# A change to a kernel

A Trainium2 kernel in raw Bass. Each change is traced through the code before it is run; then its result is given, and at the end why.

## The inputs

From the reference program:

~~~python
D_MODEL = 2048
BATCH = 1
SEQ = 128
DEPTH = 1
DEC_BATCH = 1
DEC_SEQ = 256
PAST_LEN = 128
GRID_W = 64
EPS = 1e-6
F32 = jnp.float32
SSD_HEADS = 16
SSD_HEADDIM = 64
SSD_INNER = SSD_HEADS * SSD_HEADDIM
SSD_GROUPS = 4
D_STATE = 64
CONV_W = 5
CHUNK = 128
XBC_DIM = SSD_INNER + 2 * SSD_GROUPS * D_STATE
N_HEADS = 16
KV_HEADS = 4
HEAD_DIM = 64
ATTN_INNER = N_HEADS * HEAD_DIM
KV_INNER = KV_HEADS * HEAD_DIM
Q_BLOCK = 128
ROPE_THETA = 10000.0
POOL_GROUPS = 4
POOL_INNER = 1024
POOL_GROUP_DIM = POOL_INNER // POOL_GROUPS
POOL_WINDOWS = (2, 4, 8, 16)
N_BRANCHES = 3
N_EXPERTS = 16
N_EXPERT_GROUPS = 4
EXPERTS_PER_GROUP = N_EXPERTS // N_EXPERT_GROUPS
TOP_K = 2
D_FF = 512
IN_SPLITS = (SSD_INNER, XBC_DIM, SSD_HEADS, SSD_HEADS, ATTN_INNER, KV_INNER, KV_INNER, POOL_INNER)
D_IN = SSD_INNER + XBC_DIM + 2 * SSD_HEADS + ATTN_INNER + 2 * KV_INNER + POOL_INNER + N_BRANCHES * D_MODEL
kernel_name = 'hybrid_dit_prefix_step'
~~~

The reference program's inputs, by name, type and shape:

~~~text
x_prompt: float32 [1, 128, 2048]
x_sample: float32 [1, 256, 2048]
cache_k: float32 [1, 1, 128, 4, 64]
cache_v: float32 [1, 1, 128, 4, 64]
state_ssd_fwd: float32 [1, 1, 16, 64, 64]
state_ssd_bwd: float32 [1, 1, 16, 64, 64]
c: float32 [1, 2048]
c_ctx: float32 [2048]
w_ada: float32 [1, 2048, 12288]
b_ada: float32 [1, 12288]
norm_mix: float32 [1, 2048]
norm_ffn: float32 [1, 2048]
w_in: float32 [1, 2048, 11296]
conv_w: float32 [1, 5, 1536]
conv_b: float32 [1, 1536]
a_log: float32 [1, 2, 16]
dt_bias: float32 [1, 2, 16]
d_skip: float32 [1, 16]
ssd_norm: float32 [1, 1024]
q_norm: float32 [1, 64]
k_norm: float32 [1, 64]
pool_w: float32 [1, 4, 256, 256]
pool_scale: float32 [1, 1024]
w_ssd_out: float32 [1, 1024, 2048]
w_attn_out: float32 [1, 1024, 2048]
w_pool_out: float32 [1, 1024, 2048]
w_out: float32 [1, 2048, 2048]
w_router: float32 [2048, 16]
b_router: float32 [16]
w_gate_ff: float32 [1, 16, 2048, 512]
w_up_ff: float32 [1, 16, 2048, 512]
w_down_ff: float32 [1, 16, 512, 2048]
norm_final: float32 [2048]
~~~

## The kernel

This version passes the check below. Parts that the changes do not touch are left out, as marked.

~~~python
import contextlib
import concourse.bass as bass
from concourse import mybir
from concourse.bass import ds
import numpy as np
F32 = mybir.dt.float32
F32R = mybir.dt.float32r
I32 = mybir.dt.int32
ACT = mybir.ActivationFunctionType
ALU = mybir.AluOpType
AX = mybir.AxisListType.X
P = 128
D = 2048
KB = D // P
T_CTX, T_LAT, T_PAST = 128, 256, 128
T = T_CTX + T_LAT
SEG = ((0, T_CTX), (T_CTX, T))
EPS = 1e-6
# ... lines 19 to 21 left out
NCH = T // P
POOL_WINDOWS = (2, 4, 8, 16)
NE, NG = 16, 4
# ... lines 25 to 39 left out
        self.eng, self.sem, self.n = eng, sem, 0
# ... lines 41 to 45 left out
    def chain(self, ins):
        self.did(ins)
        self.wait()
def rsqrt_steps(dve, nc, st, v, y, t):
    st.chain(nc.vector.tensor_scalar(y.bitcast(I32), v.bitcast(I32), 1, None, ALU.logical_shift_right))
    st.chain(nc.vector.tensor_scalar(y.bitcast(I32), y.bitcast(I32), -1.0, float(0x5F3759DF), ALU.mult, ALU.add))
    for _ in range(3):
        st.chain(nc.vector.tensor_tensor(t, y, y, ALU.mult))
        st.chain(nc.vector.scalar_tensor_tensor(out=t, in0=t, scalar=-0.5, in1=v, op0=ALU.mult, op1=ALU.mult))
        st.chain(nc.vector.scalar_tensor_tensor(out=y, in0=t, scalar=1.5, in1=y, op0=ALU.add, op1=ALU.mult))
class Net:
    def __init__(self, nc, io):
        self.nc, self.io = nc, io
        self.at = (nc.sbuf_base + 63) // 32 * 32
        self.top = nc.sbuf_usable_end // 32 * 32
        sb = self.keep
        self.ident = sb("ident", [P, P], F32)
        self.ones = sb("ones", [P, P], F32)
# ... lines 64 to 67 left out
        self.rstd = sb("rstd", [P, T], F32)
        self.rs_v = sb("rs_v", [P, T], F32)
        self.rs_t = sb("rs_t", [P, T], F32)
# ... lines 71 to 78 left out
        self.bank = [nc.alloc_psum_tensor(f"bank{i}", [P, 512], F32) for i in range(8)]
# ... lines 80 to 83 left out
        self.used = nc.alloc_semaphore("tile_used")
        self.ada_used = nc.alloc_semaphore("cond_tile_used")
        self.tile0 = 0
# ... lines 87 to 110 left out
        self.dve_steps.eng = dve
        return self.dve_steps
    def sem(self, name):
        return self.nc.alloc_semaphore(name)
# ... lines 115 to 144 left out
    def pe_tile(self, pe, i, body, t, out, xhi, xlo, k0, blocks, between=None):
# ... lines 146 to 156 left out
    def tiles_done(self, i, body, t):
        return self.own(self.tile(i, body, t)) + 1
# ... lines 159 to 185 left out
    N.folded = p + 1
# ... lines 187 to 222 left out
class Scan(Side):
    STEPS = 30
    def __init__(self, N):
        self.N = N
        S, keep, sem = N.S, N.keep, N.sem
# ... lines 228 to 231 left out
        after, N.at = N.at, S["xs_at"]
        S["hi"] = self.ohi = keep("ssd_out_hi", [P, 8, T], F32R)
        S["lo"] = self.olo = keep("ssd_out_lo", [P, 8, T], F32R)
        N.at = max(N.at, after)
# ... lines 236 to 247 left out
        N.at = csb_at
        self.dv, self.du, self.ds, self.dq, self.dp, self.dr, self.dsp = [
            keep("dt_" + n, [32, T], F32) for n in ("v", "u", "s", "q", "p", "r", "sp")]
        N.at = S["ptl_at"] = csb_at
        S["v"] = keep("v_heads", [P, 2, T], F32)
        N.at = N.merged_at
# ... lines 254 to 272 left out
    MID, END, NEXT = (1, 2), (127, 128), (2, 1)
# ... lines 274 to 306 left out
    def pe(self, pe):
        N, B, nc = self.N, self.N.bank, self.N.nc
# ... lines 309 to 353 left out
        for n, (g, d) in enumerate(self.steps):
# ... lines 355 to 374 left out
            for hh in range(4):
                y = B[5 + hh // 2][64 * (hh % 2):64 * (hh % 2) + 64, :]
                first, nxt = self.MID[d], self.NEXT[d]
# ... lines 378 to 391 left out
        N, B, A = self.N, self.N.bank, self.N.nc.scalar.activation
# ... lines 393 to 451 left out
    def dve(self, dve, st):
        N, B, V = self.N, self.N.bank, self.N.nc.vector
# ... lines 454 to 472 left out
        st.chain(V.scalar_tensor_tensor(out=dp[:, :], in0=dp[:, :], scalar=1.0, in1=ds_[:, :], op0=ALU.add, op1=ALU.mult))
        dve.wait_ge(self.s_v, 1)
        st.chain(V.tensor_scalar(dv[:, :], dv[:, :], 0.0, None, ALU.max))
        V.scalar_tensor_tensor(out=dsp[:, :], in0=dp[:, :], scalar=2.0, in1=dv[:, :], op0=ALU.mult, op1=ALU.add)\
# ... lines 477 to 480 left out
        V.scalar_tensor_tensor(out=cstok[:, :, :], in0=dttok[:, :, :], scalar=-1.0,
                               in1=self.aexp[:, :].unsqueeze(1).to_broadcast([P, NCH, 32]), op0=ALU.mult, op1=ALU.mult)\
# ... lines 483 to 493 left out
        for n, (g, d) in enumerate(self.steps):
# ... lines 495 to 499 left out
            pick = slice(0, 2) if d == 0 else slice(0, 3, 2)
# ... lines 501 to 509 left out
            V.tensor_tensor(xd[:, 0:2, :].rearrange("p c (h q) -> p c h q", h=4),
                            B[7][:, :].rearrange("p (c h q) -> p c h q", c=2, h=4),
                            dttok[:, 0:2, hs].unsqueeze(3).to_broadcast([P, 2, 4, HD]), ALU.mult).then_inc(self.s_xd, 1)
            V.tensor_tensor(xd[:, 2, :].rearrange("p (h q) -> p h q", h=4), B[4][:, 256:512].rearrange("p (h q) -> p h q", h=4),
                            dttok[:, 2, hs].unsqueeze(2).to_broadcast([P, 4, HD]), ALU.mult).then_inc(self.s_xd, 1)
# ... lines 515 to 537 left out
            V.tensor_tensor(ec[rows, :, :], ec[rows, :, :],
                            xs[rows, 10 + gg, T_CTX:T].unsqueeze(1).to_broadcast([64, 4, T_LAT]), ALU.mult).then_inc(self.s_cd, 1)
# ... lines 540 to 542 left out
            V.tensor_tensor(row, row, cbm[:, d:d + 1, :].to_broadcast([P, 4, T]), ALU.mult).then_inc(self.s_m, 1)
# ... lines 544 to 563 left out
def mix_phase(N):
    nc, io, body, chunks, tiles = N.nc, N.io, ADA_BODY, ADA_FIRST, ADA_FIRST * ADA_BODY
    sem = N.sem
# ... lines 567 to 569 left out
    N.cond_sum = N.keep_top("cond_sum", [P, 2], F32)
    xt = N.xt = N.merged
    N.at = N.arena
    S = N.S = {}
    S["z"] = N.keep("ssd_z", [P, 8, T], F32)
    S["xs_at"], N.at = N.at, N.arena
    sq = N.keep("x_squares", [P, 4, T], F32)
# ... lines 577 to 581 left out
    N.at = S["xs_at"] - 4 * (PADW - 4) * 4
    acc = N.keep("conv_sums", [P, 2, PADW - 4], F32)
    th = N.keep("conv_tanh", [P, 2, PADW - 4], F32)
    N.at = S["q_at"]
    wdh = N.keep("w_dt_hi", [P, KB, P], F32R)
    wdl = N.keep("w_dt_lo", [P, KB, P], F32R)
    N.at = S["btok_at"]
# ... lines 589 to 597 left out
    s_zt, scan.s_z = sem("z_tanh"), sem("z_gate")
    loaded, s_tanh, s_padded, s_zero, s_sumsel = [sem("ada_" + n) for n in ("loaded", "tanh", "padded", "zero", "sum_columns")]
    consts_in, x_in = sem("consts_in"), [sem(f"x_in{b}") for b in range(4)]
    s_sq, s_sqsum, s_row, s_fold, s_add = [sem("ada_" + n) for n in ("squares", "sqsum", "row", "fold", "add")]
    s_t, s_mhi, s_mlo = [sem("mix" + n) for n in ("_t", "_hi", "_lo")]
    s_ld, s_pads, s_dhi, s_dlo, s_dt = [sem("sin_" + n) for n in ("loads", "zero", "dthi", "dtlo", "dt")]
    scan.s_mixed, scan.s_dt = s_mlo, s_dt
    s_conv, s_fin, s_xtanh = [sem("sin_" + n) for n in ("conv", "xs", "tanh")]
    N.ada_sems, N.ada0 = (s_row, s_fold, s_add), chunks
    scan.s_fin = s_fin
    N.evac, N.blk0 = sem("block_evacuated"), blocks
    N.gate_read, N.out_read, N.m0 = sem("gate_bank_read"), sem("out_bank_read"), 0
    B = N.bank
    with nc.Block() as block:
        @block.sync
        def _(sp):
# ... lines 614 to 616 left out
            sp.dma_start(N.ident[:, :], io.ident).then_inc(consts_in, 16)
# ... lines 618 to 637 left out
        def _(pool):
            nc.gpsimd.memset(cst[:, :, :], 0.0).then_inc(s_zero, 1)
            nc.gpsimd.memset(N.ones[:, :], 1.0).then_inc(s_zero, 1)
# ... lines 641 to 644 left out
        def _(act):
# ... lines 646 to 658 left out
            for s in range(tiles):
# ... lines 660 to 662 left out
                if 13 <= s < 25 and s % 3 == 1:
                    b = s // 3 - 4
                    act.wait_ge(x_in[b], 16)
                    for h in range(2):
                        if b or h:
                            act.wait_ge(s_sqsum, max(2 * b + h - 1, 0))
                        A(sq[:, 2 * h:2 * h + 2, :], xt[:, 4 * b + 2 * h:4 * b + 2 * h + 2, :], ACT.Square).then_inc(s_sq, 1)
# ... lines 670 to 679 left out
            def evacuate(b):
                act.wait_ge(N.used, 2 * b + 2)
# ... lines 682 to 692 left out
                else:
# ... lines 694 to 696 left out
                    if j == 10:
                        act.wait_ge(scan.s_y, 8)
# ... lines 699 to 714 left out
        def _(dve):
# ... lines 716 to 723 left out
            dve.wait_ge(s_zero, 1)
            V.tensor_scalar(cst[:, :, 0:2], csilu[:, :, :], 0.5, None, ALU.mult).then_inc(s_padded, 1)
            dve.wait_ge(consts_in, 48)
            V.reduce_sum(N.cond_sum[:, :], N.ident[:, :].rearrange("p (j c) -> p c j", j=4)[:, 0:2, :], AX).then_inc(s_sumsel, 1)
# ... lines 728 to 737 left out
            def mix(k):
                if k >= 4:
                    dve.wait_ge(s_mlo, 2 * k - 6)
                for g, (a, b) in enumerate(SEG):
                    V.scalar_tensor_tensor(out=tmp[:, k % 4, a:b], in0=xt[:, k, a:b], scalar=N.mod_a[:, k, g:g + 1],
                                           in1=N.rstd[:, a:b], op0=ALU.mult, op1=ALU.mult).then_inc(s_t, 1)
# ... lines 744 to 804 left out
        def _(pe):
            pe.wait_ge(s_zero, 2)
            pe.wait_ge(s_padded, 1)
            for s in range(tiles):
# ... lines 809 to 817 left out
                if 14 <= s < 26 and s % 3 == 2:
                    b = s // 3 - 4
                    for h in range(2):
                        pe.wait_ge(s_sq, 2 * b + h + 1)
# ... lines 822 to 846 left out
    nc.clear_and_free_semaphores([loaded, s_tanh, s_padded, s_zero, s_sumsel, consts_in, *x_in, s_sq, s_sqsum, s_t, s_mhi, s_mlo,
                                  s_ld, s_pads, s_dhi, s_dlo, s_dt, s_conv, s_fin, s_xtanh, s_zt])
    nc.all_engine_barrier()
def merge_phase(N, ohi, olo, first, name, side=None, lead=0):
    nc, body = N.nc, len(MERGE_ORDER)
# ... lines 852 to 858 left out
    with nc.Block() as block:
# ... lines 860 to 871 left out
        def _(act):
# ... lines 873 to 878 left out
            for i, t, kind, o in slots:
# ... lines 880 to 882 left out
                if o % 3 == 2:
                    m = i * 4 + o // 3
                    act.wait_ge(N.out_read, N.m0 + m + 1)
                    act.wait_ge(N.used, N.own(N.tile(i, body, t)))
# ... lines 887 to 894 left out
        def _(dve):
            st = N.steps(dve)
            beside = side.dve(dve, st)
            def merge(i, t, o):
                m = i * 4 + o // 3
                dve.wait_ge(N.gate_read, N.m0 + m + 2)
                dve.wait_ge(N.used, N.tiles_done(i, body, t))
# ... lines 902 to 964 left out
class Attention(Side):
    def __init__(self, N):
        self.N = N
        S, keep, sem = N.S, N.keep, N.sem
        self.q, self.kf, self.v = S["q"], S["kf"], S["v"]
        N.at = S["ptl_at"]
        self.ptl = keep("probs_t_lat", [P, 2, 3, T_LAT], F32)
        end, N.at = N.at, S["ptl_at"] + 2 * T * 4
        self.sq = keep("head_squares", [P, 2, T], F32)
        N.at = max(N.at, end)
        self.vt = keep("v_tok", [P, 4, 256], F32)
        S["gate_at"], N.at = N.at, N.arena
        at = N.at
        self.sel = keep("head_sel", [P, 10, 32], F32)
        self.selt = keep("head_sel_t", [32, 10, P], F32)
        end, N.at = N.at, at
        self.pr = keep("probs", [P, 4, T], F32)
        N.at = max(N.at, end)
# ... lines 983 to 988 left out
        N.at = S["gate_at"]
        self.s_ld, self.s_sq, self.s_sqs, self.s_rs, self.s_bc, self.s_nrm, self.s_rot, self.s_rope, self.s_vT, self.s_v, \
            self.s_out = [sem("at_" + n) for n in ("loads", "sq", "sqs", "rs", "bc", "nrm", "rot", "rope", "vT", "v", "out")]
        self.s_sc, self.s_mx, self.s_nmx, self.s_exp, self.s_rc, self.s_p, self.s_pt, self.s_pte, self.s_pv, self.s_o = [
            sem("at_" + n) for n in ("scores", "max", "bias", "exp", "rec", "probs", "probsT", "probsT_read", "pv", "o")]
# ... lines 994 to 1000 left out
    def sp(self, sp):
# ... lines 1002 to 1009 left out
        sp.dma_start(io.kout, self.kf[:, :, 0:T_CTX]).then_inc(self.s_out, 16)
        sp.wait_ge(self.s_v, 2)
        sp.dma_start(io.vout, self.vt[:, 0, :]).then_inc(self.s_out, 16)
        for _ in range(20):
            yield
        sp.wait_ge(self.s_out, 32)
        sp.wait_ge(self.s_ld, 128)
    def pe(self, pe):
        N, B, mm, units = self.N, self.N.bank, self.N.nc.tensor.matmul, self.units
# ... lines 1019 to 1026 left out
        for b in range(10):
            pe.wait_ge(self.s_sq, b + 1)
            mm(B[4][0:32, 0:T], self.sel[:, b, :], self.sq[:, b % 2, :], start=(b == 0), stop=(b == 9)).then_inc(self.s_sqs, 1)
# ... lines 1030 to 1034 left out
        for i in range(8):
            if i < 5:
                for b in (2 * i, 2 * i + 1):
                    if b >= 2:
                        pe.wait_ge(self.s_nrm, 2 * b - 2)
                    mm(B[2 + b % 2][:, 0:T], self.selt[:, b, :], N.rstd[0:32, :], start=True, stop=True).then_inc(self.s_bc, 1)
# ... lines 1041 to 1049 left out
        for u in range(U + 3):
# ... lines 1051 to 1072 left out
            if 0 <= w < U and units[w][1] == 2:
                j, _t = units[w]
# ... lines 1075 to 1088 left out
    def act(self, act):
        N, B, A, units = self.N, self.N.bank, self.N.nc.scalar.activation, self.units
        U = len(units)
        for b in range(10):
            if b >= 2:
                act.wait_ge(self.s_sqs, b - 1)
            A(self.sq[:, b % 2, :], self.q[:, b, :] if b < 8 else self.kf[:, b - 8, 0:T], ACT.Square).then_inc(self.s_sq, 1)
# ... lines 1096 to 1128 left out
    def dve(self, dve, st):
        N, B, V, units = self.N, self.N.bank, self.N.nc.vector, self.units
# ... lines 1131 to 1141 left out
        for i in range(7):
# ... lines 1143 to 1148 left out
            if i >= 2:
                for b in (2 * i - 4, 2 * i - 3):
# ... lines 1151 to 1154 left out
                    V.tensor_tensor(x, x, N.rs_t[:, 0:T_LAT], ALU.add).then_inc(self.s_rope, 1)
# ... lines 1156 to 1158 left out
        for u in range(U + 1):
# ... lines 1160 to 1169 left out
            if u < U:
                n = T_CTX if units[u][1] == 0 else T
                for a in range(2):
# ... lines 1173 to 1175 left out
                    V.reduce_max(self.mx[:, c], B[2 + a][:, 0:n], AX).then_inc(self.s_mx, 1)
# ... lines 1177 to 1181 left out
class HeadsSplit(Side):
    def __init__(self, N):
        self.N = N
        N.at = N.arena
        self.s_hi, self.s_lo = N.sem("heads_hi"), N.sem("heads_lo")
    def act(self, act):
        S = self.N.S
# ... lines 1189 to 1191 left out
    def dve(self, dve, st):
        S = self.N.S
# ... lines 1194 to 1201 left out
class Pooling(Side):
    SUMS, PRODUCTS, HIGH, LOW = (4, 8, 12, 16), (7, 11, 15, 18), (8, 12, 16, 19), (9, 13, 17, 19)
    STEPS = 20
    def __init__(self, N):
        self.N = N
        N.at = N.arena
        S = N.S = {}
# ... lines 1209 to 1212 left out
        self.at = (8, 8 + T_CTX + 8)
        self.pad = keep("pool_padded", [P, 2, 2, self.width], F32)
        self.sums = keep("pool_sums", [P, 2, 2, self.width], F32)
# ... lines 1216 to 1219 left out
        self.s_ld, self.s_dif, self.s_mm, self.s_hi, self.s_lo, self.s_zero = [
            N.sem("po_" + n) for n in ("loads", "diff", "mm", "hi", "lo", "zero")]
    def bank(self, i, e):
# ... lines 1223 to 1229 left out
    def pool(self, pool):
        self.N.nc.gpsimd.memset(self.pad[:, :, :, :], 0.0).then_inc(self.s_zero, 1)
    def evacuate(self, act, b, done):
        N, (i, j) = self.N, divmod(b, 2)
        if b == 0:
            act.wait_ge(self.s_zero, 1)
        if i >= 2 and j == 0:
            act.wait_ge(self.s_dif, 2 * i - 2)
        act.wait_ge(N.used, done)
# ... lines 1239 to 1254 left out
        V, N = self.N.nc.vector, self.N
# ... lines 1256 to 1287 left out
    def pe(self, pe):
        for u in range(self.STEPS):
# ... lines 1290 to 1302 left out
            if u == self.STEPS - 1:
                pe.wait_ge(self.s_lo, 2 * NG)
            yield
def split_merged_phase(N):
    nc = N.nc
    s_hi, s_lo, x_in = N.sem("merged_hi"), N.sem("merged_lo"), N.sem("x_again")
# ... lines 1309 to 1328 left out
def rank_steps(st, nc, v, ahead, after, before, rank):
    q = v.shape[1]
    shape = [P, q, 4, 4]
    vi, vj = v.unsqueeze(2).to_broadcast(shape), v.unsqueeze(3).to_broadcast(shape)
    st.did(nc.vector.tensor_tensor(ahead, vi, vj, ALU.is_gt))
    st.chain(nc.vector.tensor_tensor(after, vi, vj, ALU.is_ge))
    st.chain(nc.vector.tensor_tensor(after, after, ahead, ALU.subtract))
    st.chain(nc.vector.tensor_tensor(after, after, before.unsqueeze(1).to_broadcast(shape), ALU.mult))
    st.chain(nc.vector.tensor_tensor(ahead, ahead, after, ALU.add))
    st.chain(nc.vector.reduce_sum(rank, ahead, AX))
FF_ORDER = [(kind, j, u) for kind, j in (
    ("gate", 0), ("up", 0), ("gate", 1), ("down", 0), ("up", 1), ("gate", 2), ("down", 1), ("up", 2), ("gate", 3),
    ("up", 3), ("down", 2), ("down", 3)) for u in range(8)]
# ... lines 1342 to 1350 stand in the diff
        N.at, kept_top, N.top = N.arena, N.top, N.nc.sbuf_usable_end // 32 * 32
        N.gate_w = sb("half_gate_weights", [P, NCH, NE], F32)
        N.slot = sb("slot_in_group", [P, NCH, NG], F32)
        N.most = sb("most_in_group", [P, 1], I32)
        N.iota = sb("slot_numbers", [P, P], F32)
        self.sr = sb("slot_this_round", [P, NCH, NG], F32)
        self.gws = sb("slot_weights", [P, NG, 4], F32)
        self.gcur = sb("slot_weights_now", [P, 4], F32)
        pick_at = N.at
        self.pick = sb("pick", [P, NCH, NG + 2, P], F32R)
        place_at = N.at
        self.place = sb("place", [P, NG + 1, T], F32R)
        after, N.at = N.at, pick_at
        self.turn = sb("ident_and_w_router", [P, KB, P + NE], F32)
        assert N.at <= place_at
        N.at = place_at
# ... lines 1367 to 1369 left out
        assert N.at <= after
        at = N.at = after
        self.xhi, self.xlo = [None, None], [None, None]
        for h in range(2):
            self.xhi[h], self.xlo[h] = sb(f"group_hi{h}", [P, KB, P], F32R), sb(f"group_lo{h}", [P, KB, P], F32R)
        self.th = sb("ff_tanh", [P, 512], F32)
        self.a1 = sb("ff_silu", [P, 512], F32)
        self.act = sb("ff_act", [P, 512], F32)
        self.ahi = [sb(f"ff_act_hi{h}", [P, 512], F32R) for h in range(2)]
        self.alo = [sb(f"ff_act_lo{h}", [P, 512], F32R) for h in range(2)]
        self.yhi, self.ylo = sb("ff_out_hi", [P, D], F32R), sb("ff_out_lo", [P, D], F32R)
# ... lines 1381 to 1386 stand in the diff
        assert N.at <= kept_top
        self.h = sb("h_by_token", [P, 4, 2, P + NE], F32)
        self.rows = sb("shift_turned", [32, P], F32)
        self.br = sb("b_router_sb", [P, NE], F32)
        self.before = sb("index_before", [P, 4, 4], F32)
# ... lines 1392 to 1398 left out
        self.gs, self.gr, self.gb = [sb("group_" + n, [P, NCH, NG], F32) for n in ("score", "rank", "best")]
        self.den = sb("weight_sum", [P, NCH], F32)
        self.cm = sb("most_f", [P, 1], F32)
        assert N.at <= kept_top
# ... lines 1403 to 1412 stand in the diff
    tiles = N.tile0 + iters * body
    ada_end = OUT_ORDER.index(("ada", ADA_BODY - 1))
    own_end = [OUT_ORDER.index(("own", 2 * b + 1)) for b in range(4)]
    s_x, s_sq, s_u, s_acc, s_sum, s_mod = [sem("out_" + n) for n in ("x", "squares", "scaled", "acc", "sums", "mod_a")]
    s_ld, s_bt, s_rows, s_st, s_shift, s_zero, s_turn = [
        sem("out_" + n) for n in ("loads", "shift_tr", "shift_rows", "shift_stored", "shift_here", "zero", "turn")]
    s_cp, s_cs, s_cl = [sem("out_" + n) for n in ("const_parts", "const_sums", "const")]
    s_mm, s_h, s_hh, s_hl, s_lg = [sem("out_" + n) for n in ("turned", "h", "h_hi", "h_lo", "logit_parts")]
    s_lt, s_ex, s_gb, s_cu = [sem("out_" + n) for n in ("logits", "exp", "best", "cumsum")]
# ... lines 1422 to 1429 left out
    with nc.Block() as block:
# ... lines 1431 to 1450 left out
        def _(pool):
            nc.gpsimd.memset(E.shift[:, :, :, P:P + NE], 0.0).then_inc(s_zero, 1)
        @block.scalar
        def _(act):
            A = nc.scalar.activation
            def of_block(m):
                act.wait_ge(s_x, 4 + 2 * (m + 1))
                if m >= 2:
                    act.wait_ge(s_acc, max(1, m - 2))
                A(E.xsq[:, m % 2, :], xt[:, m, :], ACT.Square).then_inc(s_sq, 1)
                for g, (lo, hi) in enumerate(SEG):
                    A(E.u[:, m, lo:hi], xt[:, m, lo:hi], ACT.Copy, scale=N.mod_a[:, m, g:g + 1]).then_inc(s_u, 1)
            for i in range(iters):
                for t, (kind, _o) in enumerate(OUT_ORDER):
# ... lines 1465 to 1472 left out
                    if i == 0 and t == 3:
                        A(E.turn[:, :, 0:P], N.ident[:, :].unsqueeze(1).to_broadcast([P, KB, P]), ACT.Copy).then_inc(s_turn, 1)
                    if i == 1 and t == 9:
                        act.wait_ge(s_cs, 1)
                        act.wait_ge(s_zero, 1)
# ... lines 1478 to 1483 left out
            act.wait_ge(N.used, N.own(tiles))
# ... lines 1485 to 1492 left out
        def _(dve):
            V = nc.vector
            V.sem_inc(s_x, 4)
# ... lines 1496 to 1499 left out
            def of_block(m):
                dve.wait_ge(s_sq, m + 1)
# ... lines 1502 to 1506 left out
            for i in range(iters):
                for t, (kind, o) in enumerate(OUT_ORDER):
                    if kind == "own":
                        N.dve_lo(dve, i, body, t)
                    if kind == "own" and o % 2 == 1:
                        m = 4 * i + o // 2
                        dve.wait_ge(N.used, N.tiles_done(i, body, t))
                        for g, (lo, hi) in enumerate(SEG):
                            V.scalar_tensor_tensor(out=xt[:, m, lo:hi], in0=B[m % 2][:, lo:hi], scalar=N.mods[:, 2 * KB + m, g:g + 1],
                                                   in1=xt[:, m, lo:hi], op0=ALU.mult, op1=ALU.add).then_inc(s_x, 1)
# ... lines 1517 to 1520 left out
                    if i == 1 and t == 3:
                        dve.wait_ge(s_ld, 80)
                        for g in range(2):
                            V.tensor_tensor(E.lgp[:, g * NE:(g + 1) * NE, :].rearrange("p e k -> p k e"), E.turn[:, :, P:P + NE],
                                            shift[:, :, g:g + 1].to_broadcast([P, KB, NE]), ALU.mult).then_inc(s_cp, 1)
                        dve.wait_ge(s_cp, 2)
                        V.reduce_sum(E.const[:, :], E.lgp[:, 0:2 * NE, :], AX).then_inc(s_cp, 1)
# ... lines 1528 to 1531 left out
            dve.wait_ge(s_sum, 1)
# ... lines 1533 to 1554 left out
            V.reduce_sum(E.lt[:, :], E.lgp[:, :, :], AX).then_inc(s_lt, 1)
# ... lines 1556 to 1583 left out
        def _(pe):
            mm = nc.tensor.matmul
            for i in range(iters):
                for t, (kind, o) in enumerate(OUT_ORDER):
                    if kind == "ada":
                        ada_product(N, pe, i, body, t, o)
                    else:
                        if o % 2 == 0:
                            pe.wait_ge(s_x, i * 8 + (o + 2))
# ... lines 1593 to 1595 left out
                    if i == 0 and t == 0:
                        nc.tensor.transpose(B[5][0:32, 0:P], shift.rearrange("p k g -> p (k g)"), N.ident[:, :]).then_inc(s_bt, 1)
                    if i == 1 and t == 5:
                        pe.wait_ge(s_cp, 3)
                        pe.wait_ge(s_rows, 1)
                        mm(B[5][:, 0:2 * NE], N.ones[:, :], E.const[:, :], start=True, stop=True).then_inc(s_cs, 1)
            pe.wait_ge(s_turn, 1)
            for n, (q, c) in enumerate(units):
                bank = B[ring[q % 2][c]]
# ... lines 1605 to 1607 left out
                elif q == 1:
                    pe.wait_ge(s_cl, 1)
                    pe.wait_ge(N.ada_sems[2], N.ada0 + iters)
                    pe.wait_ge(s_x, 2 * KB + 4)
# ... lines 1612 to 1615 left out
                if n == 2:
                    pe.wait_ge(s_acc, KB - 1)
                    pe.wait_ge(s_x, 2 * KB + 4)
                    for cc in range(NCH):
                        last = mm(B[1][:, cc:cc + 1], E.acc[:, cc * P:(cc + 1) * P], N.ones[:, 0:1], start=True, stop=True)
                    last.then_inc(s_sum, 1)
# ... lines 1622 to 1624 left out
            for c in range(NCH):
                for b in range(c + 1):
                    mm(B[7][:, c * NG:(c + 1) * NG], (E.tri if b == c else N.ones)[:, :], E.gb[:, b, :], start=(b == 0), stop=(b == c))
            for b in range(NCH):
                last = mm(B[7][:, 16:16 + NG], N.ones[:, :], E.gb[:, b, :], start=(b == 0), stop=(b == NCH - 1))
            last.then_inc(s_cu, 1)
# ... lines 1631 to 1686 stand in the diff
                                act.wait_ge(E.s_si, i * 8 + ((g0 + half) * 4 + j + 1))
                                A(E.th[:, :], B[(0, 7)[j % 2]][:, :], ACT.Tanh, scale=0.5).then_inc(E.s_th, 1)
# ... lines 1689 to 1697 stand in the diff
                if r:
                    act.wait_ge(E.s_out, 80 * r)
                    for t in range(-LEAD, 0):
                        N.act_hi(act, 0, body, t)
                for p in range(8):
                    group_high(g0 * 8, p, p % 2, E.xhi[0])
# ... lines 1704 to 1720 stand in the diff
                st = Steps(dve, E.st_sem)
                st.n = STEPS * r
                st.chain(V.tensor_scalar(E.sr[:, :, :], N.slot[:, :, :], float(-P * r), None, ALU.add))
                for g in range(NG):
                    for c in range(NCH):
                        V.tensor_scalar(E.pick[:, c, g, :], N.iota[:, :], E.sr[:, c, g:g + 1], None, ALU.is_equal)\
                            .then_inc(E.s_pick, 1)
                dve.wait_ge(E.s_w, r + 1)
                for g in range(NG):
                    V.tensor_copy(E.gws[:, g, :], B[4][:, g * NE + 4 * g:g * NE + 4 * g + 4]).then_inc(E.s_ws, 1)
                def group_low(n, p, bank, x, xh):
                    dve.wait_ge(E.s_gh, n + (p + 1))
                    V.tensor_tensor(x[:, 2 * p:2 * p + 2, :], B[bank][:, :].rearrange("p (a b) -> p a b", a=2)[:, :, 0:P],
                                    xh[:, 2 * p:2 * p + 2, :].bitcast(F32), ALU.subtract).then_inc(E.s_gl, 1)
                def out_low(n, c):
                    dve.wait_ge(E.s_yh, n + (c + 1))
                    V.tensor_tensor(E.ylo[:, c * 512:(c + 1) * 512], B[2 + c][:, :], E.yhi[:, c * 512:(c + 1) * 512].bitcast(F32),
                                    ALU.subtract).then_inc(E.s_yl, 1)
                def add_block(n, m, bank=6):
                    if m == 0:
                        dve.wait_ge(E.s_x, n * 2 + 2)
                    dve.wait_ge(E.s_sc, n + (m + 1))
                    for g, (lo, hi) in enumerate(SEG):
                        x = N.merged[:, m, lo:hi]
                        V.scalar_tensor_tensor(out=x, in0=B[bank][:, lo:hi], scalar=N.mods[:, 5 * KB + m, g:g + 1],
                                               in1=x, op0=ALU.mult, op1=ALU.add).then_inc(E.s_x, 1)
                def activate(i, half, j):
# ... lines 1748 to 1753 left out
                    dve.wait_ge(N.used, N.tiles_done(i, body, half * GL + UP_END[j]))
                    V.scalar_tensor_tensor(out=E.act[:, :], in0=E.a1[:, :], scalar=E.gcur[:, j:j + 1], in1=B[1][:, :],
                                           op0=ALU.mult, op1=ALU.mult).then_inc(E.s_act, 1)
                def group(i, half):
                    for t in range(GL):
                        if i * body + half * GL + t + LEAD < 2 * body:
                            N.dve_lo(dve, i, body, half * GL + t)
                        if t < 4 and i + half:
                            out_low((i * 2 + (g0 + half - 1)) * 4, t)
                        if t == 5:
                            dve.wait_ge(E.s_act, i * 8 + ((g0 + half) * 4 + 1))
                            dve.wait_ge(E.s_ws, g0 + NG)
                            V.tensor_copy(E.gcur[:, :], E.gws[:, ds(i * 2 + half, 1), :].rearrange("p a c -> p (a c)"))\
                                .then_inc(E.s_gc, 1)
# ... lines 1768 to 1774 stand in the diff
                            if t == ACT_TR[j]:
# ... lines 1776 to 1806 stand in the diff
                        tok = slice(c * P, (c + 1) * P)
                        rhs = E.pick[:, c, ds(g, 2), :].rearrange("p a s -> p (a s)")
                        nc.tensor.matmul(o, N.hhi[:, k, tok], rhs, start=(c == 0), stop=False)
# ... lines 1810 to 1816 stand in the diff
                    o, f = B[banks[m % len(banks)]][:, 0:T], slice(m * P, (m + 1) * P)
                    rhs = E.place[:, ds(i * 2 + half, 1), :].rearrange("p a t -> p (a t)")
                    nc.tensor.matmul(o, E.yhi[:, f], rhs, start=True, stop=False)
                    nc.tensor.matmul(o, E.ylo[:, f], rhs, start=False, stop=True).then_inc(E.s_sc, 1)
                def product(i, t, out, parts, k0, first, last):
                    n = N.own(N.tile(i, body, t))
                    s = n % W
                    pe.wait_ge(N.lo_done, n + 1)
                    for kk in range(2):
                        (xh, xl), w = parts(k0 + kk), slice(kk * 512, kk * 512 + 512)
                        nc.tensor.matmul(out, xh, N.whi[:, s, w], start=(first and kk == 0), stop=False)
                        nc.tensor.matmul(out, xl, N.whi[:, s, w], start=False, stop=False)
                        ins = nc.tensor.matmul(out, xh, N.wlo[:, s, w], start=False, stop=(last and kk == 1))
                    ins.then_inc(N.used, 1)
                def of_group(half):
                    return lambda k: (E.xhi[half][:, k, :], E.xlo[half][:, k, :])
# ... lines 1833 to 1846 stand in the diff
                                                               N.ident[:, :])
                                last.then_inc(E.s_at, 1)
                        for p, (bank, tiles, _at) in enumerate(PICKS):
# ... lines 1850 to 1862 stand in the diff
                            product(i, half * GL + t, B[1][:, :], of_group(half), 2 * u, u == 0, u == 7)
                        else:
                            if u == 0:
                                pe.wait_ge(E.s_al, i * 8 + ((g0 + half) * 4 + j + 1))
                            if j == 0 and u % 2 == 0 and i + half:
                                pe.wait_ge(E.s_yl, (i * 2 + (g0 + half - 1)) * 4 + (u // 2 + 1))
                            elif j == 0 and u == 0 and r:
                                pe.wait_ge(E.s_yl, g0 * 4)
                            product(i, half * GL + t, B[2 + u // 2][:, :], of_act(j), 2 * (u % 2), j == 0 and u % 2 == 0,
# ... lines 1872 to 1882 left out
                pe.wait_ge(E.s_pl, g0 + NG)
                pe.wait_ge(E.s_zero, 1)
                for p in range(8):
                    if p >= 2:
                        pe.wait_ge(E.s_gl, g0 * 8 + p - 1)
                    for bl in range(2):
                        last = pick_block(0, 2 * p + bl, p % 2, bl)
                    last.then_inc(E.s_ga, 1)
# ... lines 1891 to 1904 stand in the diff
    merge_phase(N, N.S["hi"], N.S["lo"], True, "ssd", Attention(N))
    merge_phase(N, N.S["hi"], N.S["lo"], False, "attn", HeadsSplit(N))
    pooling = Pooling(N)
    merge_phase(N, N.S["hi"], N.S["lo"], False, "pool", pooling, 2 * POOL_BLOCKS)
    N.at = N.arena
# ... lines 1910 to 1917 stand in the diff
def blocks_b(w):
    k, n = w.shape
    return w.reshape(k // 256, 2, P, n // 512, 512).transpose(3, 0, 2, 1, 4).reshape(n // 512, k // 256, P, TILE)
def feature_major(x, blocks):
# ... lines 1922 to 1924 left out
def lay_out(a):
# ... lines 1926 to 1942 left out
    gate, up, down = [[flat(blocks_b(w[e])) for e in range(NE)]
# ... lines 1944 to 1976 left out
        before=np.broadcast_to(np.tri(4, k=-1, dtype=f), (P, 4, 4)),
# ... lines 1978 to 2011 left out
    y, k, v, st = [np.asarray(res["out_" + n]) for n, _shape in OUTPUTS]
    y = y.transpose(2, 1, 0).reshape(1, T, D)
    k = k.transpose(2, 1, 0).reshape(1, 1, T_CTX, KV, HD)
    st = st.reshape(2, HD, 2, 2, 4, HD).transpose(3, 2, 0, 4, 5, 1).reshape(2, 1, 1, SSD_H, HD, HD)
    return (np.ascontiguousarray(y[:, :T_CTX]), np.ascontiguousarray(y[:, T_CTX:]), np.ascontiguousarray(k),
            v.reshape(1, 1, T_CTX, KV, HD), np.ascontiguousarray(st[0]), np.ascontiguousarray(st[1]))
~~~

## The check

Each version is built for the chip and then run in the instruction-level simulator with its race detector on. The run must end, and the outputs must be finite and agree with the reference within bounds. A version can fail by a data race, a semaphore race, a deadlock, NaN or inf, wrong values, a read of memory that it has not written, or a refusal by the build. The simulator fills memory that was never written with NaN and refuses most reads of bytes that still belong to an earlier tile.

## Change 1, to the kernel above

~~~diff
--- before.py
+++ after.py
@@ -1342,9 +1342,13 @@
 GATE_END = [FF_ORDER.index(("gate", j, 7)) for j in range(4)]
 UP_END = [FF_ORDER.index(("up", j, 7)) for j in range(4)]
 ACT_TR = [min(UP_END[j] + 5, FF_ORDER.index(("down", j, 0))) for j in range(4)]
-SCATTER_AT = [2, 4, 6, 8, 10, 12, 14, 16, 18, 25, 27, 29, 31, 33, 36, 39]
-PICKS = [(1, (24, 25), 26), (0, (27, 28), 29), (0, (31, 33), 34), (0, (35, 36), 37),
+OUT_SPLIT = [FF_ORDER.index(("down", 3, 2 * c + 1)) + 2 for c in range(3)]
+LAST_SCATTER = {OUT_SPLIT[1]: (0, 1), OUT_SPLIT[2]: (2, 3)}
+LAST_ADD = {OUT_SPLIT[1]: (0,), OUT_SPLIT[1] + 1: (1,), OUT_SPLIT[2]: (2, 3)}
+SCATTER_AT = [3, 6, 9, 12, 15, 22, 32, 40, 46, 70, 73, 76, 79, 86, 89, 92]
+PICKS = [(1, (24, 25), 26), (0, (27, 28), 29), (0, (31, 33), 34), (0, (36, 37), 38),
          (1, (48, 49), 50), (7, (51, 52), 53), (7, (55, 57), 58), (7, (60, 61), 62)]
+PICK_AFTER = [max([0] + [q + 1 for q in range(p) if PICKS[q][0] == PICKS[p][0]]) for p in range(8)]
 class Experts:
     def __init__(self, N):
         sb, sem = N.keep, N.sem
@@ -1381,6 +1385,9 @@
         after, N.at = N.at, at
         self.y = sb("y_normed", [P, KB, T], F32)
         self.sq = sb("y_squares", [P, 4, T], F32)
+        self.diag = sb("root_diagonal", [P, NCH, P], F32)
+        self.nv, self.ny, self.nt = [sb("y_root_" + n, [P, NCH], F32) for n in ("v", "y", "t")]
+        assert N.at <= after
         N.at = at
         self.shift = sb("shift_rows", [P, 2, KB, P + NE], F32)
         self.u = sb("x_scaled", [P, KB, T], F32)
@@ -1403,10 +1410,10 @@
         N.at, N.top = after, kept_top
         names = ("picked", "place_tr", "place", "weights", "weights_sb", "steps", "gathered", "group_hi", "group_lo", "tanh",
                  "silu", "act", "act_tr", "act_hi", "act_lo", "y_hi", "y_lo", "scattered", "x_added", "gate_now", "zero",
-                 "squares", "sums", "y", "y_stored")
+                 "squares", "sums", "y", "y_stored", "diagonal", "root")
         (self.s_pick, self.s_ptr, self.s_pl, self.s_w, self.s_ws, self.st_sem, self.s_ga, self.s_gh, self.s_gl, self.s_th,
          self.s_si, self.s_act, self.s_at, self.s_ah, self.s_al, self.s_yh, self.s_yl, self.s_sc, self.s_x,
-         self.s_gc, self.s_zero, self.s_sq, self.s_sum, self.s_y, self.s_out) = [sem("ff_" + n) for n in names]
+         self.s_gc, self.s_zero, self.s_sq, self.s_sum, self.s_y, self.s_out, self.s_diag, self.s_root) = [sem("ff_" + n) for n in names]
 def out_phase(N, E):
     nc, io, xt, B, sem = N.nc, N.io, N.merged, N.bank, N.sem
     body, iters = len(OUT_ORDER), KB // 4
@@ -1631,56 +1638,63 @@
     N.tile0 += iters * body
     N.ada0 += iters
     N.top = nc.sbuf_usable_end // 32 * 32
-def in_round(N, eng, r):
-    if r == 0:
-        return contextlib.nullcontext()
-    return eng.If(eng.value_load(N.most[0:1, 0:1], min_val=0, max_val=T) > P * r)
-STEPS = 13
-def expert_round(N, E, r):
+def rounds(eng, most, run):
+    run(0)
+    with eng.If(most[0] > P):
+        run(1)
+        with eng.If(most[0] > 2 * P):
+            run(2)
+STEPS = 15
+def expert_rounds(N, E):
     nc, B, body = N.nc, N.bank, NG // 2 * len(FF_ORDER)
     A, V = nc.scalar.activation, nc.vector
-    g0 = NG * r
+    first = N.tile0
     GL = len(FF_ORDER)
-    def picked(i, half):
+    def picked(g0, i, half):
         return (i * 2 + (g0 + half + 1)) * 8
-    def scattered(i, half):
+    def scattered(g0, i, half):
         return (max(i * 2 + half - 1, 0) + g0) * KB
     with nc.Block() as block:
         @block.sync
         def _(sp):
-            with in_round(N, sp, r):
+            most = []
+            def run(r):
+                g0 = NG * r
+                N.tile0 = first + 2 * body * r
                 if r:
                     for n in range(N.tile0, N.tile0 + R):
                         N.load(sp, n)
                 for n in range(N.tile0 + R, N.tile0 + 2 * body):
                     N.load(sp, n)
+                if r == 0:
+                    most.append(sp.value_load(N.most[0:1, 0:1], min_val=0, max_val=T))
                 for lo, hi in ((0, 4), (4, 8), (8, 12), (12, 14), (14, 16)):
                     sp.wait_ge(E.s_y, KB * r + hi)
                     sp.dma_start(N.io.y[:, lo:hi, :], E.y[:, lo:hi, :]).then_inc(E.s_out, 16)
-                if r:
-                    sp.wait_ge(E.s_out, 80 * (r + 1))
-            if r == NCH - 1:
-                sp.wait_ge(E.s_out, 80)
+                sp.wait_ge(E.s_out, 80 * (r + 1))
+            rounds(sp, most, run)
         @block.gpsimd
         def _(pool):
-            if r == 0:
-                nc.gpsimd.memset(E.pick[:, :, NG:NG + 2, :].bitcast(F32), 0.0).then_inc(E.s_zero, 1)
+            nc.gpsimd.memset(E.pick[:, :, NG:NG + 2, :].bitcast(F32), 0.0).then_inc(E.s_zero, 1)
         @block.scalar
         def _(act):
-            with in_round(N, act, r):
+            most = []
+            def run(r):
+                g0 = NG * r
+                N.tile0 = first + 2 * body * r
                 def group_high(n, p, bank, x):
                     act.wait_ge(E.s_ga, n + (p + 1))
                     A(x[:, 2 * p:2 * p + 2, :], B[bank][:, :].rearrange("p (a b) -> p a b", a=2)[:, :, 0:P], ACT.Copy)\
                         .then_inc(E.s_gh, 1)
-                def out_high(i, half, c):
-                    act.wait_ge(N.used, N.tiles_done(i, body, half * GL - 1))
+                def out_high(i, last_tile, c):
+                    act.wait_ge(N.used, N.tiles_done(i, body, last_tile))
                     A(E.yhi[:, c * 512:(c + 1) * 512], B[2 + c][:, :], ACT.Copy).then_inc(E.s_yh, 1)
                 def group(i, half):
                     for t in range(GL):
                         if i * body + half * GL + t + LEAD < 2 * body:
                             N.act_hi(act, i, body, half * GL + t)
                         if t < 4 and i + half:
-                            out_high(i, half, t)
+                            out_high(i, half * GL - 1, t)
                         for j in range(4):
                             if t == GATE_END[j] + 2:
                                 act.wait_ge(N.used, N.tiles_done(i, body, half * GL + GATE_END[j]))
@@ -1689,9 +1703,11 @@
                             if t == ACT_TR[j]:
                                 act.wait_ge(E.s_at, i * 8 + ((g0 + half) * 4 + j + 1))
                                 A(E.ahi[j % 2][:, :], B[6][:, :], ACT.Copy).then_inc(E.s_ah, 1)
+                        if i + half == 2 and t in OUT_SPLIT:
+                            out_high(1, GL + t - 2, OUT_SPLIT.index(t))
                         for p, (bank, _tiles, at) in enumerate(PICKS):
                             if t == at and i * 2 + half < NG - 1:
-                                group_high(picked(i, half), p, bank, E.xhi[1 - half])
+                                group_high(picked(g0, i, half), p, bank, E.xhi[1 - half])
                 for g in range(NG):
                     act.wait_ge(E.s_ptr, NG * r + g + 1)
                     A(E.place[:, g + 1, :], B[g][:, 0:T], ACT.Copy).then_inc(E.s_pl, 1)
@@ -1704,17 +1720,25 @@
                 for i in range(0, 2):
                     for half in range(2):
                         group(i, half)
-                for c in range(4):
-                    out_high(2, 0, c)
                 for m in range(KB):
+                    if m == 2:
+                        out_high(1, 2 * GL - 1, 3)
                     act.wait_ge(E.s_x, (NG - 1 + g0) * KB * 2 + 2 * m + 4)
                     if m >= 4:
                         act.wait_ge(E.s_sum, KB * r + m - 3)
                     A(E.sq[:, m % 4, :], N.merged[:, m, :], ACT.Square).then_inc(E.s_sq, 1)
+                if r == 0:
+                    most.append(act.value_load(N.most[0:1, 0:1], min_val=0, max_val=T))
+            rounds(act, most, run)
         @block.vector
         def _(dve):
-            with in_round(N, dve, r):
-                if r == 0:
+            most = []
+            def run(r):
+                g0 = NG * r
+                N.tile0 = first + 2 * body * r
+                if r:
+                    dve.wait_ge(E.s_out, 80 * r)
+                else:
                     V.sem_inc(E.s_act, 1)
                     V.sem_inc(E.s_si, 1)
                     V.sem_inc(E.s_x, 2)
@@ -1768,7 +1792,7 @@
                             dve.wait_ge(E.s_gc, i * 2 + (g0 + half + 1))
                         for m in range(KB):
                             if t == SCATTER_AT[m] and i + half:
-                                add_block(scattered(i, half), m)
+                                add_block(scattered(g0, i, half), m)
                         for j in range(4):
                             if t == min(UP_END[j] + 2, ACT_TR[j]):
                                 activate(i, half, j)
@@ -1776,31 +1800,48 @@
                                 dve.wait_ge(E.s_ah, i * 8 + ((g0 + half) * 4 + j + 1))
                                 V.tensor_tensor(E.alo[j % 2][:, :], B[6][:, :], E.ahi[j % 2][:, :].bitcast(F32), ALU.subtract)\
                                     .then_inc(E.s_al, 1)
+                        if i + half == 2 and t in OUT_SPLIT:
+                            out_low((NG - 1 + g0) * 4, OUT_SPLIT.index(t))
+                        if i + half == 2:
+                            for m in LAST_ADD.get(t, ()):
+                                add_block((NG - 1 + g0) * KB, m, (6, 7)[m % 2])
                         for p, (bank, _tiles, at) in enumerate(PICKS):
                             if t == at and i * 2 + half < NG - 1:
-                                group_low(picked(i, half), p, bank, E.xlo[1 - half], E.xhi[1 - half])
+                                group_low(picked(g0, i, half), p, bank, E.xlo[1 - half], E.xhi[1 - half])
                 if r:
                     for t in range(-LEAD, 0):
                         N.dve_lo(dve, 0, body, t)
                 for p in range(8):
                     group_low(g0 * 8, p, p % 2, E.xlo[0], E.xhi[0])
+                if r == 0:
+                    most.append(dve.value_load(N.most[0:1, 0:1], min_val=0, max_val=T))
                 for i in range(0, 2):
                     for half in range(2):
                         group(i, half)
-                for c in range(4):
-                    out_low((NG - 1 + g0) * 4, c)
-                for m in range(KB):
+                for m in range(4, KB):
+                    if m == 7:
+                        out_low((NG - 1 + g0) * 4, 3)
                     add_block((NG - 1 + g0) * KB, m, (6, 7)[m % 2])
                 dve.wait_ge(E.s_sum, KB * (r + 1))
-                st.chain(V.tensor_scalar(N.rs_v[:, :], B[0][:, 0:T], 1.0 / D, EPS, ALU.mult, ALU.add))
-                rsqrt_steps(dve, nc, st, N.rs_v[:, :], N.rstd[:, :], N.rs_t[:, :])
+                one = N.ident[:, :].unsqueeze(1).to_broadcast([P, NCH, P])
+                st.chain(V.tensor_tensor(E.diag[:, :, :], B[0][:, 0:T].rearrange("p (c f) -> p c f", c=NCH), one, ALU.mult))
+                st.chain(V.reduce_sum(E.nt[:, :], E.diag[:, :, :], AX))
+                st.chain(V.tensor_scalar(E.nv[:, :], E.nt[:, :], 1.0 / D, EPS, ALU.mult, ALU.add))
+                rsqrt_steps(dve, nc, st, E.nv[:, :], E.ny[:, :], E.nt[:, :])
                 assert st.n == STEPS * (r + 1)
+                V.tensor_tensor(E.diag[:, :, :], E.ny[:, :].unsqueeze(2).to_broadcast([P, NCH, P]), one, ALU.mult)\
+                    .then_inc(E.s_diag, 1)
+                dve.wait_ge(E.s_root, r + 1)
                 for k in range(KB):
                     V.scalar_tensor_tensor(out=E.y[:, k, :], in0=N.merged[:, k, :], scalar=N.gains[:, 2, k:k + 1],
-                                           in1=N.rstd[:, :], op0=ALU.mult, op1=ALU.mult).then_inc(E.s_y, 1)
+                                           in1=B[1][:, 0:T], op0=ALU.mult, op1=ALU.mult).then_inc(E.s_y, 1)
+            rounds(dve, most, run)
         @block.tensor
         def _(pe):
-            with in_round(N, pe, r):
+            most = []
+            def run(r):
+                g0 = NG * r
+                N.tile0 = first + 2 * body * r
                 def pick_block(g, k, bank, bl):
                     o = B[bank][:, bl * 256:(bl + 1) * 256]
                     for c in range(NCH):
@@ -1810,7 +1851,7 @@
                         last = nc.tensor.matmul(o, N.hlo[:, k, tok], rhs, start=False, stop=(c == NCH - 1))
                     return last
                 def scatter(i, half, m, banks=(6,)):
-                    n = scattered(i, half)
+                    n = scattered(g0, i, half)
                     if m % 4 == 0:
                         pe.wait_ge(E.s_yl, (i * 2 + (g0 + half - 1)) * 4 + (m // 4 + 1))
                     pe.wait_ge(E.s_x, n * 2 + (2 * m + 4 - 2 * len(banks)))
@@ -1833,14 +1874,18 @@
                 def of_act(j):
                     return lambda k: (E.ahi[j % 2][:, k * P:(k + 1) * P], E.alo[j % 2][:, k * P:(k + 1) * P])
                 def group(i, half):
-                    pe.wait_ge(E.s_gl, picked(i, half))
+                    pe.wait_ge(E.s_gl, picked(g0, i, half))
                     for t, (kind, j, u) in enumerate(FF_ORDER):
                         for m in range(KB):
                             if t == SCATTER_AT[m] and i + half:
+                                pe.wait_ge(E.s_al, i * 8 + ((g0 + half) * 4 + sum(at < t for at in ACT_TR)))
                                 scatter(i, half, m)
+                        if i + half == 2:
+                            for m in LAST_SCATTER.get(t, ()):
+                                scatter(2, 0, m, (6, 7))
                         for jj in range(4):
                             if t == ACT_TR[jj]:
-                                pe.wait_ge(E.s_x, scattered(i, half) * 2 + (2 * sum(at < t for at in SCATTER_AT if i + half) + 2))
+                                pe.wait_ge(E.s_x, scattered(g0, i, half) * 2 + (2 * sum(at < t for at in SCATTER_AT if i + half) + 2))
                                 pe.wait_ge(E.s_act, i * 8 + ((g0 + half) * 4 + jj + 2))
                                 for q in range(4):
                                     last = nc.tensor.transpose(B[6][:, q * P:(q + 1) * P], E.act[:, q * P:(q + 1) * P],
@@ -1850,13 +1895,13 @@
                             if i * 2 + half == NG - 1:
                                 break
                             if t == tiles[0]:
-                                pe.wait_ge(E.s_gl, picked(i, half) + p)
+                                pe.wait_ge(E.s_gl, picked(g0, i, half) + PICK_AFTER[p])
                             if t in tiles:
                                 last = pick_block(i * 2 + (half + 1), 2 * p + tiles.index(t), bank, tiles.index(t))
                             if t == tiles[1]:
                                 last.then_inc(E.s_ga, 1)
                         if u == 0 and j > 0 and kind != "down" and i * 2 + half < NG - 1:
-                            pe.wait_ge(E.s_gl, picked(i, half) + sum(at < t for _b, _t, at in PICKS))
+                            pe.wait_ge(E.s_gl, picked(g0, i, half) + sum(at < t for _b, _t, at in PICKS))
                         if kind == "gate":
                             product(i, half * GL + t, B[(0, 7)[j % 2]][:, :], of_group(half), 2 * u, u == 0, u == 7)
                         elif kind == "up":
@@ -1891,14 +1936,20 @@
                 for i in range(0, 2):
                     for half in range(2):
                         group(i, half)
-                for m in range(KB + 2):
+                for m in range(4, KB + 2):
                     if m < KB:
                         scatter(2, 0, m, (6, 7))
-                    if m >= 2:
-                        pe.wait_ge(E.s_sq, KB * r + m - 1)
-                        nc.tensor.matmul(B[0][:, 0:T], N.ones[:, :], E.sq[:, (m - 2) % 4, :], start=(m == 2), stop=(m == KB + 1))\
+                    for k in (0, 1, 2) if m == 4 else (m - 2,):
+                        pe.wait_ge(E.s_sq, KB * r + k + 1)
+                        nc.tensor.matmul(B[0][:, 0:T], N.ones[:, :], E.sq[:, k % 4, :], start=(k == 0), stop=(k == KB - 1))\
                             .then_inc(E.s_sum, 1)
-    N.tile0 += 2 * body
+                pe.wait_ge(E.s_diag, r + 1)
+                nc.tensor.matmul(B[1][:, 0:T], N.ones[:, :], E.diag[:, :, :].rearrange("p c f -> p (c f)"), start=True, stop=True)\
+                    .then_inc(E.s_root, 1)
+                if r == 0:
+                    most.append(pe.value_load(N.most[0:1, 0:1], min_val=0, max_val=T))
+            rounds(pe, most, run)
+    N.tile0 = first + 2 * body * NCH
 def build(nc, io):
     N = Net(nc, io)
     mix_phase(N)
@@ -1910,8 +1961,7 @@
     split_merged_phase(N)
     E = Experts(N)
     out_phase(N, E)
-    for r in range(NCH):
-        expert_round(N, E, r)
+    expert_rounds(N, E)
 def blocks_a(w):
     k, n = w.shape
     return w.reshape(k // 1024, 8, P, n // P, P).transpose(3, 0, 2, 1, 4).reshape(n // P, k // 1024, P, TILE)
~~~

### Trace

1. Hunks in order.
 - Constants: new `OUT_SPLIT`, `LAST_SCATTER`, `LAST_ADD` and `PICK_AFTER`. `SCATTER_AT` is spread out to 92, and one pick moves to (36, 37), 38.
 - Buffers: `diag`, `nv`, `ny`, `nt` are placed behind `sq`, over the group buffers.
 - Semaphores: `s_diag` and `s_root` are added.
 - Rounds: one block with nested `If`s, and `most` is loaded per engine.
 - ACT: `out_high` takes a tile; chunks 0 to 2 of the last output move into the last group, chunk 3 to m == 2 of the tail.
 - DVE: `out_low` and `add_block` 0 to 3 move likewise; the root is computed on [P, NCH] values and broadcast through bank 1.
 - PE: an `s_al` wait before each in-group scatter, the last output's scatters 0 to 3 in the last group, weaker pick waits, a shorter tail, the root matmul.

2. Positions. `FF_ORDER` has 96 entries: gate0 0-7, up0 8-15, gate1 16-23, down0 24-31, up1 32-39, gate2 40-47, down1 48-55, up2 56-63, gate3 64-71, up3 72-79, down2 80-87, down3 88-95. `ACT_TR` = 20, 44, 68, 84. `OUT_SPLIT` = 91, 93, 95. `LAST_SCATTER` = {93: (0, 1), 95: (2, 3)}; `LAST_ADD` = {93: (0,), 94: (1,), 95: (2, 3)}. Only i = 1, half = 1 gives i + half == 2.

3. Are chunks complete when `out_high(1, GL + t - 2, c)` reads them? At t = 91 it waits for tile 89, down3 u = 1, the last product into B[2]. At 93 it is tile 91 for B[3], at 95 tile 93 for B[4]. Chunk 3 waits for tile 2*GL - 1. Each matches.

4. Does the early write of `yhi` chunk 0 hit scatters still reading the previous output? Scatters 0-3 read it at t = 3, 6, 9, 12; chunk 1 is read up to t = 40, chunk 2 up to 76. The `N.used` increments of tiles 89, 91 and 93 come later on PE, and the Trainium skill on TensorE states that matmuls complete in program order. Chunk 3 is read at 79, 86, 89, 92, before the last tile. `ylo` follows through `s_yh`. That is safe.

5. Bank 6 within a group. A scatter with banks (6,) waits `s_x >= 2n + 2m + 2`. `V.sem_inc(E.s_x, 2)` starts the count at 2 and each block adds 2, so the wait means that every earlier block has been added. Transposes at `ACT_TR` also use bank 6: at t = 20, five scatters lie before it and the wait is 2n + 12, all five added. The next scatter, m = 5 at t = 22, waits for `s_al` of j = 0, the last reader of the transposed data. At t = 84 thirteen positions precede it (3 to 79), and the wait covers them. Scatters 13, 14, 15 follow at 86, 89, 92, with no transpose after them.

6. Bank 6 where the last output starts early. At t = 93 PE runs `scatter(2, 0, 0, (6, 7))`. With n = (3 + g0)*16, `banks[0 % 2]` is 6, and the wait is `2 * m + 4 - 2 * len(banks)` = 0 above 2n, that is `s_x >= 2n`. In round 0, n = 48 and the wait is 96.
 How many blocks does 96 mean? 2 + 2*blocks = 96 gives 47. Block 47 is m = 15 of the previous output, scattered at t = 92 into bank 6. That scatter itself waited for 2*32 + 30 + 2 = 96, so the new wait is already met and adds nothing.
 The question is whether anything else holds PE until DVE has read bank 6 in `add_block(..., 15)`.

7. Other waits on PE between the two scatters.
 - `s_yl` for m = 0 asks for (3 + g0)*4 + 1 = 13. DVE gives that in `out_low(..., 0)` at its t = 91, ahead of `add_block` 15 at its t = 92, so it does not cover the read.
 - The product of tile 92 waits `N.lo_done`. `dve_lo` is called `LEAD` tiles ahead, so that split also stands before DVE's t = 92.
 - The down branch waits on `s_al` only at u == 0 (t = 88), and its `s_yl` waits need j == 0; tile 92 is j = 3, u = 4.
 - The `s_al` wait added in this change belongs to the `SCATTER_AT` loop, not to `LAST_SCATTER`; picks break in the last group; no `ACT_TR` falls here.
 - Inside `scatter` only the two waits quoted stand before the matmuls.
 So PE's matmul of m = 0 into B[6] (columns 0:T) and DVE's two `scalar_tensor_tensor` reads of B[6] for m = 15 are unordered. `s_x` after block 15 would be 98; the first PE wait for 98 belongs to scatter m = 1, after m = 0 has been issued.

8. Did the old form have this gap? Its tail used the same 2n wait, but scatter 15 stood at t = 39, and the transposes at 44 and later waited for all sixteen adds. The two-bank allowance assumes that block n - 1 used the other bank, while it used bank 6. Moving scatters 13 to 15 past t = 84 removed the ordering. A slow PE product may hide it in time, but nothing guarantees it.

9. Bank 7 for m = 1: gate3 used it, and its reads precede the `s_act` of j = 3 that the transposes at 84 waited for. No conflict there.

10. Deadlock check of the new tail. DVE at 91 needs ACT's chunk 0, which needs PE tile 89. PE at 93 needs DVE's 91. DVE's add 0 at 93 needs PE's scatter 0. PE at 95 needs 2n + 4 and 2n + 6, given by DVE's adds at 93 and 94. In the tail, scatter 8 needs chunk 2 (DVE's 95) and scatter 12 needs chunk 3, which DVE makes before add 7 after ACT's m == 2. ACT's squares 0 and 1 need only adds 0 and 1. It advances.

11. Picks. The moved pick in bank 0 at 36, 37 is copied at 38; gate2 at 40 waits for four. Pick 5 enters bank 7 with `PICK_AFTER` 0; that bank's gate1 was consumed before the `s_act` wait at t = 44. Pick 4 in bank 1 waits for pick 0, and up1 was consumed by the same `s_act`. These close.

12. New buffers. `y` is 24576 bytes and `sq` 6144, so `diag` (1536) and the three small tiles end near 32352, inside the four 8192-byte group tiles (32768). The tiles beneath are last read by up3 at t = 79, before the first square. The root: ones times diag(ny) repeats each token's value on all partitions; `s_diag` and `s_root` order it. The steps are 3 + 2 + 9 = 14 visible chains plus `sr`, which is 15 = `STEPS`.

13. Forecast. Everything else traced holds; the fault is the unordered TensorE write of bank 6 at t = 93 of the last group against the VectorE read of block 15. The Trainium skill's PSUM page asks that such accesses be semaphore-guarded by bank and quadrant, and this pair has no guard. It is in round 0, so every run meets it. The race detector is expected to report a data race on bank 6 first.

Verdict before the run: it fails with a data race (chance of passing: 6 in 100).

### Result

The version failed with a data race.

~~~text
PsumBankConflict: PSUM bank conflict (core 0): PE WRITE(bank6) and the earlier DVE READ(bank6) both use PSUM bank 6, partitions 0-31, and nothing orders them: the earlier instruction is DVE instruction #1723 and engine PE is only synchronized with DVE instructions through #1720.
Prior Instruction I-21702 : DVE TensorScalarPtr out=[dt.float32@merged_60_set+5888:[[6144, 128], [1, 256]]] in=[dt.float32@bank6_set+128:[[512, 128], [1, 256]], dt.float32@mods_51_set+191:[[192, 128], [1, 1]], dt.float32@merged_60_set+5888:[[6144, 128], [1, 256]]] op0=AluOpType.mult reverse0=False op1=AluOpType.add reverse1=False apply_transpose=False is_tensor_scalar_addr=False is_scalar_tensor_tensor=True is_tensor_tensor_scan=False negate_second_output=False  update:S[ff_x_added]++1
Current Instruction I-27818 :  PE Matmult wait:S[ff_x_added]>=96 out=[dt.float32@bank6_set:[[512, 128], [1, 384]]] in=[dt.float32r@place_12089_set+1536:[[1920, 128], [1, 384]], dt.float32r@ff_out_hi_12105_set:[[2048, 128], [1, 128]]] start_tensor_calc=True stop_tensor_calc=False tile_size=(128, 128) tile_position=(0, 0) 
~~~

## Trying a fix

Steps 6 to 8 found this: PE waits for `ff_x_added` 96 before writing bank6, while DVE #1723 reads block 15 from it. The repair can supply 98 for m = 0; a floor of 2 in `scatter` does so, leaving every other count unchanged.

~~~diff
--- before.py
+++ after.py
@@ -1855,5 +1855,5 @@
                     if m % 4 == 0:
                         pe.wait_ge(E.s_yl, (i * 2 + (g0 + half - 1)) * 4 + (m // 4 + 1))
-                    pe.wait_ge(E.s_x, n * 2 + (2 * m + 4 - 2 * len(banks)))
+                    pe.wait_ge(E.s_x, n * 2 + max(2, 2 * m + 4 - 2 * len(banks)))
                     o, f = B[banks[m % len(banks)]][:, 0:T], slice(m * P, (m + 1) * P)
                     rhs = E.place[:, ds(i * 2 + half, 1), :].rearrange("p a t -> p (a t)")
~~~

The wait of 98 covers both DVE reads of block 15, issued at its t = 92 after a scatter that PE has already issued at its own t = 92, so no cycle arises. Scatter 1 already asks for 98, so the count is reachable, and no space changes. The remaining risk is a fault hidden behind this one, in the new tail, the root matmul or the nested rounds; the counts traced there close. Chance of passing: 85 in 100.

The patched version passed the check.

The run confirms that PE and DVE are ordered on bank 6 at t = 93, in the simulator's rounds as run; the patched version was not run on a chip. The patch cures the fault: the m = 0 matmul now waits for both segments of block 15. It gives up only the overlap of that scatter with those reads and keeps the early scatters. The floor changes no other scatter's count, and no further place to mend shows in the printed lines.

## Why change 1 failed

The rule that decides the case is on the Trainium skill's PSUM page: guard accesses by bank and quadrant. In the passing kernel the same wait was covered otherwise: the last in-group scatter stood at t = 39, and the transposes from t = 44 waited for all sixteen adds. The tail's `s_yl` wait for m = 0 covered it too, because DVE ran `out_low` for chunk 0 only after the last group, behind block 15's adds. The change took away both: it moved scatter 15 past the last transposes, and `out_low` for chunk 0 to t = 91, ahead of block 15's adds. That page measured overlapping TensorE writes and VectorE reads raising `PSUM_COLLISION`, mostly with wrong data, so a chip is exposed whenever the two overlap; that timing is not run.

The trace in hindsight. Steps 6 and 7 decided it: the count of blocks behind the wait, and each other wait on PE between t = 92 and 93. Step 8 is right about the transposes, but its sentence that moving scatters 13 to 15 past t = 84 removed the ordering is false as it stands: with `out_low` for chunk 0 still in the tail, the `s_yl` wait of 13 would have kept PE behind block 15's adds. The early `out_low`, which step 7 notes for the new form, was needed as well. The pass of the patched version supports, for the simulator only, the closures in steps 4, 5 and 9 to 12: the early `yhi` rewrite, the picks, the tail's order, the space and the root. Step 7 used `LEAD` and `dve_lo`, whose definitions are left out; the message, by the point up to which it has PE synchronized with DVE, confirms that their wait did not cover the read.

To carry over. When a scatter that alternates two banks is moved up behind one that uses a single bank, recount its first wait: the two-bank allowance assumes the preceding block used the other bank. Check also which later waits used to cover that block's read.
